# A change to a kernel

A Trainium2 kernel in Tile. Each change is traced through the code before it is run; then its result is given, and at the end why.

## The inputs

From the reference program:

~~~python
D_MODEL = 1024
BATCH = 1
SEQ = 1024
DEPTH = 2
N_EVEN = (DEPTH + 1) // 2
N_ODD = DEPTH // 2
ALPHA = (2 * DEPTH) ** 0.25
BETA = (8 * DEPTH) ** -0.25
LN_EPS = 1e-5
SC_WIDTH = D_MODEL
SC_KERNEL = 3
SSM_INNER = D_MODEL
SSM_HEADDIM = 64
SSM_HEADS = SSM_INNER // SSM_HEADDIM
SSM_GROUPS = 2
SSM_STATE = 128
SSM_CONV = 4
SSM_CHUNK = 128
SSM_XBC = SSM_INNER + 2 * SSM_GROUPS * SSM_STATE
MIX0_IN = 3 * SC_WIDTH + SSM_INNER + SSM_XBC + SSM_HEADS
MIX0_OUT = SC_WIDTH + SSM_INNER
FOX_HEADS = 16
FOX_HEADDIM = D_MODEL // FOX_HEADS
FOX_WIDTH = FOX_HEADS * FOX_HEADDIM
FOX_IN = 3 * FOX_WIDTH + FOX_HEADS
FOX_BLOCK = 128
D_FF = 2816
FFN_KERNEL = 3
kernel_name = 'hybrid_sconv_ssd_fox_deepnorm'
~~~

The reference program's inputs, by name, type and shape:

~~~text
x: float32 [1, 1024, 1024]
sc_ssm_w_in: float32 [1, 1024, 5648]
sc_conv_w: float32 [1, 3, 1024]
ssm_conv_w: float32 [1, 4, 1536]
ssm_conv_b: float32 [1, 1536]
ssm_dt_bias: float32 [1, 16]
ssm_a_log: float32 [1, 16]
ssm_d: float32 [1, 16]
ssm_norm_g: float32 [1, 1024]
sc_ssm_w_out: float32 [1, 2048, 1024]
fox_w_in: float32 [1, 1024, 3088]
fox_b_f: float32 [1, 16]
fox_w_out: float32 [1, 1024, 1024]
ffn_w_up: float32 [2, 1024, 5632]
ffn_conv_w: float32 [2, 3, 5632]
ffn_conv_b: float32 [2, 5632]
ffn_w_down: float32 [2, 2816, 1024]
ln_mix_g: float32 [2, 1024]
ln_mix_b: float32 [2, 1024]
ln_ffn_g: float32 [2, 1024]
ln_ffn_b: float32 [2, 1024]
~~~

## The kernel

This version passes the check below. Parts that the changes do not touch are left out, as marked.

~~~python
import math
from contextlib import ExitStack
from itertools import chain
import concourse.bass as bass
import concourse.tile as tile
from concourse import mybir
from concourse._compat import with_exitstack
from concourse.masks import make_identity
F32 = mybir.dt.float32
F32R = mybir.dt.float32r
BF16 = mybir.dt.bfloat16
AF = mybir.ActivationFunctionType
ALU = mybir.AluOpType
PSUM = bass.MemoryType.PSUM
DRAM = bass.MemoryType.DRAM
P = 128
L = 1024
D = 1024
NT = L // P
KD = D // P
NH = 16
DFF = 2816
NFF = DFF // P
ALPHA = 4.0 ** 0.25
EPS = 1e-5
MASKED = 1e38
LAG, VLAG = 2, 4
XLAG = 2
LEAD = 12
FILL, FILL7 = 36, 72
class Ring:
    def __init__(self, places):
        self.places, self.n = list(places), -1
    def __call__(self):
        self.n += 1
        return self.places[self.n % len(self.places)]
class Net:
    def __init__(self, ctx, tc, io):
        self.ctx, self.tc, self.nc, self.io = ctx, tc, tc.nc, io
        pool = lambda name, **k: ctx.enter_context(tc.tile_pool(name=name, **k))
        self.const = pool("const", bufs=1)
        self.xp = pool("xT", bufs=1)
        self.wp = pool("w", bufs=1)
        self.ps = pool("ps", bufs=1, space=PSUM)
        self.mm_next, self.after, self.late = 0, [], []
        self.low_engine = self.nc.vector
        self.dr = pool("dr", bufs=1, space=DRAM)
        self.small = pool("small", bufs=4)
        self.consts()
    def mm_ps(self):
        n, self.mm_next = self.mm_next, (self.mm_next + 1) % 3
        return self.ps.tile([P, L], F32, tag=f"mm{n}", name="mm")
    def sm_ps(self):
        return self.ps.tile([P, 512], F32, tag="sm", name="sm", bufs=2)
    def consts(self):
        nc, c, io = self.nc, self.const, self.io
        self.ident = c.tile([P, P], F32, name="ident")
        make_identity(nc, self.ident)
        self.tri = c.tile([P, P], F32, name="tri")
        nc.gpsimd.memset(self.tri, 1.0)
        nc.gpsimd.affine_select(out=self.tri, in_=self.tri, compare_op=ALU.is_ge, fill=0.0,
                                base=0, pattern=[[1, P]], channel_multiplier=-1)
        self.ones = c.tile([P, P], F32, name="ones")
        nc.gpsimd.memset(self.ones, 1.0)
        self.nhalf = c.tile([P, 16], F32, name="nhalf")
        nc.gpsimd.memset(self.nhalf, -0.5)
    def params(self):
        nc, c, io = self.nc, self.const, self.io
        def load(name, shape, src):
            t = c.tile(shape, F32, name=name)
            nc.sync.dma_start(t, src)
            return t
        self.ffn_cw = load("ffn_cw", [P, 2, 44, 3], io["ffn_conv_w"])
        self.ffn_cb = load("ffn_cb", [P, 2, 44], io["ffn_conv_b"])
        self.sc_cw = load("sc_cw", [P, 8, 3], io["sc_conv_w"])
        self.ssm_cw = load("ssm_cw", [P, 12, 4], io["ssm_conv_w"])
# ... lines 77 to 82 left out
        self.b_f = load("b_f", [P, NH], row(io["fox_b_f"]))
    def split(self, high, low, src, engine=None):
        self.nc.scalar.copy(high, src)
        (engine or self.nc.vector).tensor_sub(low, src, high.bitcast(F32))
    def raw(self, src):
        t = self.wp.tile([P, D], F32, tag="wraw", name="wraw", bufs=2)
        self.nc.sync.dma_start(t, src)
        return t
    def weight(self, src, into=None):
        h, l = into or [self.wp.tile([P, D], F32R, tag=t, name=t, bufs=2) for t in ("wh", "wl")]
        self.split(h, l, self.raw(src), self.low_engine)
        return h, l
    def pair(self, pool, tag, bufs):
        return [pool.tile([P, D], F32R, tag=tag + x, name=tag + x, bufs=bufs) for x in "hl"]
    def new_xT(self):
        self.xh = self.xp.tile([P, KD, L], F32R, tag="xh", name="xh")
        self.xl = self.xp.tile([P, KD, L], F32R, tag="xl", name="xl")
        self.fresh = 2
    def project(self, *srcs):
        nc = self.nc
        ws = [src if isinstance(src, (tuple, list)) else self.weight(src) for src in srcs]
        ps = [self.mm_ps() for _ in srcs]
        steps = [(half, k, t, n) for k in range(KD) for t in range(len(srcs)) for n in range(3) for half in range(2)]
        if self.fresh > 0:
            self.fresh -= len(srcs)
            steps.sort(key=lambda s: s[0])
        for half, k, t, n in steps:
            if half:
                while self.after:
                    self.after.pop(0)()
            h, l = ws[t]
            w, x = ((h, self.xh), (h, self.xl), (l, self.xh))[n]
            hs = slice(half * 512, half * 512 + 512)
            nc.tensor.matmul(ps[t][:, hs], lhsT=w[:, k * P:(k + 1) * P], rhs=x[:, k, hs],
                             start=(k == 0 and n == 0), stop=(k == KD - 1 and n == 2))
        return ps if len(srcs) > 1 else ps[0]
    def conv(self, out, ps, w, bias=None):
        nc = self.nc
        K = w.shape[-1]
        if bias is None:
            nc.scalar.activation(out, ps, AF.Copy, scale=w[:, K - 1:K])
        else:
            nc.scalar.activation(out, ps, AF.Identity, scale=w[:, K - 1:K], bias=bias)
        for s in range(1, K):
            nc.vector.scalar_tensor_tensor(out=out[:, s:], in0=ps[:, :L - s], scalar=w[:, K - 1 - s:K - s],
                                           in1=out[:, s:], op0=ALU.mult, op1=ALU.add)
    def big(self, pool, n, name, dtype=F32):
        return pool.tile([P, 2, L], dtype, tag=f"{pool.name}{n}", name=name)
    def two(self, *a):
        t = self.big(*a)
        return [t[:, 0, :], t[:, 1, :]]
    def new_combinations(self):
        flat = [self.xp.tile([P, KD, L], F32R, tag=t, name=t).rearrange("p k l -> p (k l)") for t in ("xh", "xl")]
        at = [f[:, n * 2048:(n + 1) * 2048] for f in flat for n in range(4)]
        at += [self.big(self.xe, n, "xc", F32R).rearrange("p k l -> p (k l)") for n in range(6)]
        at = [a.rearrange("p (k l) -> p k l", k=4) for a in at]
        self.xc = [(at[2 * m], at[2 * m + 1]) for m in range(7)]
    def to_xc(self, m, i, half):
        ps = self.sm_ps()
        for k in range(4):
            self.nc.tensor.transpose(ps[:, k * P:(k + 1) * P], half[:, k * P:(k + 1) * P], self.ident)
        ts = slice(i % 4 * P, i % 4 * P + P)
        h, l = self.xc[m]
        self.split(h[:, :, ts], l[:, :, ts], ps.rearrange("p (k t) -> p k t", k=4))
    def combine(self, i, r):
        V = self.nc.vector
        a, b = r[i], r[i + 4]
        lo, hi = slice(0, 512), slice(512, D)
        self.to_xc(2, i, b[:, hi])
        V.tensor_sub(a[:, lo], b[:, lo], a[:, lo])
        self.to_xc(3, i, a[:, lo])
        V.tensor_sub(b[:, lo], b[:, hi], b[:, lo])
        V.tensor_sub(a[:, hi], a[:, hi], b[:, hi])
        V.tensor_sub(b[:, hi], b[:, hi], a[:, lo])
        self.to_xc(4, i, b[:, hi])
        V.tensor_add(a[:, hi], a[:, hi], a[:, lo])
        self.late += [(5, i, b[:, lo]), (6, i, a[:, hi])]
    def late_combinations(self):
        while self.late:
            self.to_xc(*self.late.pop(0))
    def pair_a(self, a, ops):
        h, l = ops(), ops()
        self.split(h, l, a)
        return {n: (h[:, s], l[:, s]) for n, s in (("a11", slice(0, 512)), ("a12", slice(512, D)))}
    def pair_b(self, w, a, b, ops, sums):
        G = self.nc.gpsimd
        lo, hi = slice(0, 512), slice(512, D)
        s12, s34 = sums(), sums()
        G.tensor_tensor(s12[:, lo], b[:, lo], b[:, hi], op=ALU.add)
        G.tensor_tensor(s12[:, hi], s12[:, lo], a[:, lo], op=ALU.subtract)
        G.tensor_tensor(s34[:, lo], a[:, lo], b[:, lo], op=ALU.subtract)
        G.tensor_tensor(s34[:, hi], a[:, hi], s12[:, hi], op=ALU.subtract)
        def split(names, s):
            h, l = ops(), ops()
            self.split(h, l, s)
            w.update((n, (h[:, c], l[:, c])) for n, c in zip(names, (lo, hi)))
        split(("s1", "s2"), s12)
        bb = ops()
        self.split(bb[:, lo], bb[:, hi], b[:, hi])
        w["a22"] = bb[:, lo], bb[:, hi]
        yield
        split(("s3", "s4"), s34)
    def multiply(self, bank, w, m, more=False):
        x = self.xc[m]
        steps = [(k, n) for k in range(4) for n in range(3)]
        for k, n in steps:
            a, b = ((0, 0), (0, 1), (1, 0))[n]
            self.nc.tensor.matmul(bank, lhsT=w[a][:, k * P:(k + 1) * P], rhs=x[b][:, k, :],
                                  start=not more and (k, n) == steps[0], stop=(k, n) == steps[-1],
                                  skip_group_check=True)
    def pair_begin(self, w, c):
        xy = self.mm_ps()
        x, y = xy[:, :512], xy[:, 512:]
        self.multiply(x, w["a11"], 0)
        self.multiply(y, w["a12"], 1)
        self.nc.scalar.copy(c[:, 0, :], x)
        self.nc.vector.tensor_add(c[:, 0, :], c[:, 0, :], y)
        return x
    def pair_end(self, w, c, x, sixth_late):
# ... lines 202 to 204 left out
        def p5():
            self.multiply(z, w["s1"], 3)
            nc.scalar.copy(c[:, 3, :], z)
        def p7():
            self.multiply(v, w["s3"], 5)
            V.tensor_add(c[:, 3, :], c[:, 3, :], v)
        def p6():
            self.multiply(x, w["s2"], 4, more=True)
            nc.scalar.copy(c[:, 1:3, :], x.unsqueeze(1).broadcast_to([P, 2, 512]))
            V.tensor_add(c[:, 3, :], c[:, 3, :], x)
        def p3():
            self.multiply(z, w["s4"], 2, more=True)
# ... lines 217 to 219 left out
        V.tensor_add(c[:, 1:3, :], c[:, 1:3, :], zv.rearrange("p (a b) -> p a b", a=2))
    def down(self, ys, ws, evac, late=0, order=range(NT), lag=XLAG):
        nc = self.nc
        n = len(ys)
        blocks = [order[:3]] + [[i] for i in order[3:]] if late else [[i] for i in order]
        after = self.after
        for block in blocks:
            ps = {i: self.mm_ps() for i in block}
            for js in (range(n - late), range(n - late, n)):
                for i in block:
                    for j in js:
                        (yh, yl), (wh, wl) = ys[j], ws[j]
                        for m, (y, w) in enumerate(((yh, wh), (yh, wl), (yl, wh))):
                            for hs in (slice(0, 512), slice(512, D)):
                                nc.tensor.matmul(ps[i][:, hs], lhsT=y[:, i * P:(i + 1) * P], rhs=w[:, hs],
                                                 start=(j == 0 and m == 0), stop=(j == n - 1 and m == 2))
            while len(after) > lag - 1:
                after.pop(0)()
            after += [then for then in [evac(i, ps[i]) for i in block] if then]
# ... lines 239 to 252 left out
    def inv_sqrt(self, out, var, n):
        v = self.small.tile([P, n], F32, tag="isq", name="isq")
        self.nc.vector.tensor_scalar_add(v, var, EPS)
        self.nc.gpsimd.tensor_tensor(out, v, self.nhalf[:, :n], op=ALU.pow)
    def thin_weight(self, src, into):
        nc = self.nc
        raw = self.wp.tile([P, KD, P], F32, tag="wraw", name="wraw", bufs=2)
        nc.gpsimd.memset(raw, 0.0)
        nc.sync.dma_start(raw[:, :, :NH], src)
        self.split(*into, raw.rearrange("p k c -> p (k c)"))
        return into
    def token_major_16(self, ps, t):
        nc = self.nc
        nc.scalar.copy(t[:NH], ps[:NH])
        tp = self.sm_ps()
        for i in range(NT):
            nc.tensor.transpose(tp[:, i * NH:(i + 1) * NH], t[:NH, i * P:(i + 1) * P], self.ident[:NH, :NH])
        return tp
    def ln_params(self, pool, g, b, tag=None):
        t = [pool.tile([P, D], F32, name=n, **(dict(tag=tag, bufs=2) if tag else {})) for n in ("lng", "lnb")]
        for x, src in zip(t, (g, b)):
            self.nc.sync.dma_start(x, src.broadcast_to([P, D]))
        return t
    def layer_norm(self, r, ps, rsum, lg, lb, spare=None):
        nc, V = self.nc, self.nc.vector
        t = lambda name: self.small.tile([P, 1], F32, tag=name, name=name)
        nm, sq, rs = t("nm"), t("sq"), t("rs")
        V.tensor_scalar_mul(nm, rsum, -1.0 / D)
        squares, y = (ps, r) if spare is None else (spare, ps)
        nc.scalar.activation(squares, r, AF.Square, bias=nm, accum_out=sq)
        V.scalar_tensor_tensor(out=y, in0=r, scalar=nm, in1=lg, op0=ALU.add, op1=ALU.mult)
        V.tensor_scalar(sq, sq, 1.0 / D, EPS, op0=ALU.mult, op1=ALU.add)
        nc.gpsimd.tensor_tensor(rs, sq, self.nhalf[:, :1], op=ALU.pow)
        V.scalar_tensor_tensor(out=r, in0=y, scalar=rs, in1=lb, op0=ALU.mult, op1=ALU.add)
    def to_xT(self, i, r):
        nc = self.nc
        ts = slice(i * P, (i + 1) * P)
        for q in range(2):
            ps = self.sm_ps()
            for k in range(4):
                nc.tensor.transpose(ps[:, k * P:(k + 1) * P], r[:, (4 * q + k) * P:(4 * q + k + 1) * P], self.ident)
            ks = slice(4 * q, 4 * q + 4)
            self.split(self.xh[:, ks, ts], self.xl[:, ks, ts], ps.rearrange("p (k t) -> p k t", k=4))
    def ffn(self, layer, r, last):
        nc, tc, io = self.nc, self.tc, self.io
        xh, xl = self.xh, self.xl
        with tc.tile_pool(name=f"ffn{layer}", bufs=1) as fp:
            lg, lb = self.ln_params(fp, io["ln_ffn_g"][layer], io["ln_ffn_b"][layer])
            rsum = self.small.tile([P, NT], F32, tag="rsum", name="rsum", bufs=1)
            def up(j):
                t, begun = [], []
                if j == 0:
                    begun = self.project(*[io["ffn_w_up"][layer, c] for c in (j, NFF + j)])
                for c in (j, NFF + j):
                    ps = begun.pop(0) if begun else self.project(io["ffn_w_up"][layer, c])
                    a = fp.tile([P, L], F32, tag="ug", name="ug", bufs=4)
                    self.conv(a, ps, self.ffn_cw[:, layer, c], self.ffn_cb[:, layer, c:c + 1])
                    t.append(a)
                u, g = t
                nc.scalar.activation(g, g, AF.Silu)
                nc.vector.tensor_mul(u, u, g)
                h, l = self.pair(fp, "y", 4)
                self.split(h, l, u)
                return h, l
            spare = fp.tile([P, D], BF16, name="spare")
            ys = []
            groups = [range(g, g + 2) for g in range(0, NFF - 4, 2)] + [range(NFF - 4, NFF)]
            for group in groups:
                first, final = group[0] == 0, group[-1] == NFF - 1
                while len(ys) < min(group[-1] + 2, NFF):
                    ys.append(up(len(ys)))
                ws = []
                for n, j in enumerate(group):
                    into = self.pair(fp, "w", 3) if n < 3 else \
                        [fp.tile([P, D], F32R, tag="ug", name="w" + x, bufs=4) for x in "hl"]
                    ws.append(self.weight(io["ffn_w_down"][layer, j], into))
                if final and not last:
                    self.new_xT()
                def evac(i, ps):
                    nc.vector.scalar_tensor_tensor(out=r[i], in0=r[i], scalar=ALPHA if first else 1.0, in1=ps,
                                                   op0=ALU.mult, op1=ALU.add,
                                                   **({"accum_out": rsum[:, i:i + 1]} if final else {}))
                    if final:
                        self.layer_norm(r[i], ps, rsum[:, i:i + 1], lg, lb, spare if i > 4 else None)
                        if last:
                            nc.sync.dma_start(io["out"][i * P:(i + 1) * P, :], r[i])
                        else:
                            return lambda: self.to_xT(i, r[i])
                self.down([ys[j] for j in group], ws, evac, late=1 if final else 0)
    def ffn_pairs(self, layer):
        nc, tc, io = self.nc, self.tc, self.io
        V = nc.vector
        y_d = self.dr.tile([NFF, P, L], F32, name="y_d")
        ops = Ring(self.two(self.eb, 3, "wo", F32R))
        second = Ring([self.wp.tile([P, L], F32R, tag="wl", name="wo", bufs=2) for _ in range(2)])
        sums = Ring(self.two(self.eb, 2, "ws"))
        cs = Ring([self.big(self.eb, n, "c").rearrange("p k l -> p (k l)").rearrange("p (a b) -> p a b", a=4)
                   for n in range(2)])
        wide = {t: [self.wp.tile([P, L], F32, tag=t, name=n, bufs=2) for n in ns]
                for t, ns in (("wraw", ("wr", "wr")), ("wh", ("wr", "ug")), ("wl", ("ug", "ug")))}
        raws = Ring(wide["wraw"] + wide["wh"][:1])
        ug = Ring(wide["wh"][1:] + wide["wl"])
        def raw(c, t=None):
            t = raws() if t is None else t
            nc.sync.dma_start(t, io["ffn_w_up"][layer, c])
            return t
        def gate(j, c):
            flat = c.rearrange("p a b -> p (a b)")
            u, g = ug(), ug()
            for a, n, s in ((u, j, slice(0, L)), (g, NFF + j, slice(L, 2 * L))):
                self.conv(a, flat[:, s], self.ffn_cw[:, layer, n], self.ffn_cb[:, layer, n:n + 1])
            nc.scalar.activation(g, g, AF.Silu)
            V.tensor_mul(u, u, g)
            nc.sync.dma_start(y_d[j], u)
        a = [raw(0), raw(1)]
        w = [self.pair_a(t, o) for t, o in zip(a, (ops, second))]
        c = [cs(), cs()]
        third, last_of_half, fourth = self.after
        last_of_half()
        x = [self.pair_begin(w[0], c[0])]
        third()
        self.late_combinations()
        fourth()
        self.after.clear()
        self.late_combinations()
        ops.places += [self.rp.tile([P, L], F32R, tag=f"r{i}", name="wo") for i in (0, 4, 1, 5, 2, 6, 3, 7)]
        for _ in self.pair_b(w[0], a[0], raw(NFF), ops, sums):
            pass
        x.append(self.pair_begin(w[1], c[1]))
        then = self.pair_b(w[1], a[1], raw(NFF + 1), ops, sums)
        next(then)
        for j in range(NFF):
            if 2 <= j + 1 < NFF:
                a, b = raw(j + 1), raw(NFF + j + 1)
                w.append(self.pair_a(a, ops))
                then = self.pair_b(w[j + 1], a, b, ops, sums)
                next(then)
            self.pair_end(w[j], c[j], x[j], j == 0)
            next(then, None)
            if 2 <= j + 1 < NFF:
                c.append(cs())
                x.append(self.pair_begin(w[j + 1], c[j + 1]))
            gate(j, c[j])
        *staged, last = [self.wp.tile([P, D], F32, tag=t, name="raw", bufs=2) for t in ("wraw", "wraw", "wh", "wh")]
        staged = Ring(staged)
        rsum = self.small.tile([P, NT], F32, tag="rsum", name="rsum", bufs=1)
        spare = self.spare
        of = lambda pool, n: self.two(pool, n, "yw", F32R)
        fours = lambda a: [a[n:n + 4] for n in range(0, len(a), 4)]
        side = lambda: fours([t for n in range(6) for t in of(self.xe, n)] + of(self.eb, 0) + of(self.eb, 1))
        corner = lambda: [of(self.eb, 2) + of(self.eb, 3)]
        def centre(*tags):
            t = [self.xp.tile([P, KD, L], F32R, tag=t, name="yw" + t) for t in tags]
            return fours([a[:, k, :] for a in t for k in range(KD)])
        groups = [lambda: centre("xh", "xl"), side, lambda: centre("xh") + corner(), side,
                  lambda: centre("xl") + corner(), side]
        done = 0
        for n, places in enumerate(groups):
            begins, final = n == 0, n == len(groups) - 1
            ys, ws = [], []
            for place in places():
                for into, src in ((ys, y_d[done]), (ws, io["ffn_w_down"][layer, done])):
                    raw = staged()
                    nc.sync.dma_start(raw, src)
                    h, l = place[2 * (into is ws):][:2]
                    self.split(h, l, raw)
                    into.append((h, l))
                done += 1
            if begins:
                staged.places.append(last)
                r = [self.rp.tile([P, D], F32, tag=f"r{i}", name=f"r{i}") for i in range(NT)]
                for i in range(NT):
                    nc.sync.dma_start(r[i], self.x_d[i * P:(i + 1) * P, :])
            if final:
                lg, lb = self.two(self.eb, 2, "ln")
                nc.sync.dma_start(lg, io["ln_ffn_g"][layer].broadcast_to([P, D]))
                nc.sync.dma_start(lb, io["ln_ffn_b"][layer].broadcast_to([P, D]))
                self.new_xT()
            def evac(i, ps):
                V.scalar_tensor_tensor(out=r[i], in0=r[i], scalar=ALPHA if begins else 1.0, in1=ps,
                                       op0=ALU.mult, op1=ALU.add,
                                       **({"accum_out": rsum[:, i:i + 1]} if final else {}))
                if final:
                    self.layer_norm(r[i], ps, rsum[:, i:i + 1], lg, lb, spare if i > 4 else None)
                    return lambda: self.to_xT(i, r[i])
            self.down(ys, ws, evac, late=2 if begins else 1 if final else 0)
        assert done == NFF
        return r
    def mixer0(self):
        nc, tc, io = self.nc, self.tc, self.io
        V = nc.vector
        win = io["sc_ssm_w_in"]
        self.new_xT()
        self.fresh = 0
        first = []
        for k in range(KD):
            if k < 2:
                first.append(self.weight(win[32 + k]))
            raw = self.rp.tile([P, L], F32, tag=f"r{k}", name="xraw")
            nc.sync.dma_start(raw, io["xT"][k])
            self.split(self.xh[:, k, :], self.xl[:, k, :], raw)
        ya_d = self.dr.tile([8, P, L], F32, name="ya_d")
        acs_d = self.dr.tile([P, P], F32, name="acs_d")
        u_d = self.dr.tile([8, P, L], F32, name="u_d")
        self.x_d = self.dr.tile([L, D], F32, name="x_d")
        halves = lambda t: [t[:, :512], t[:, 512:]]
        cv = Ring(self.two(self.eb, 0, "cv"))
        if True:
            xs = [self.rp.tile([P, D], F32, tag=f"r{c}", name=f"xs{c}") for c in range(NT)]
            if True:
                rest = self.two(self.xe, 1, "Rx")
                rx, xdts = rest[:1], Ring(halves(rest[1]))
                bcs = self.two(self.xe, 2, "bc") + self.two(self.xe, 3, "bc")
                btoks = self.two(self.xe, 4, "btok")
                rest = self.two(self.xe, 5, "xy")
                xdds, yos = Ring(halves(rest[0])), Ring(halves(rest[1]))
                rest = self.two(self.eb, 2, "S")
                Ss = [Ring(halves(t)) for t in rest]
                rest = self.two(self.eb, 3, "sm")
# ... lines 472 to 486 left out
                ea = self.small.tile([P, NH], F32, tag="ea", name="ea", bufs=1)
# ... lines 488 to 533 left out
                def ssd(c, g):
# ... lines 535 to 540 left out
                    R = Rs()
# ... lines 542 to 570 left out
                    if c < NT - 1:
                        S = Ss[g]()
# ... lines 573 to 591 left out
            rstd = self.const.tile([P, 16], F32, name="rstd")
            def inv_rms(g, total):
                qps = self.sm_ps()
                for i in range(NT):
                    nc.tensor.matmul(qps[:, i:i + 1], lhsT=total[:, i * P:(i + 1) * P], rhs=self.ones[:, 0:1],
                                     start=True, stop=True)
                ms = self.small.tile([P, NT], F32, tag="ms", name="ms", bufs=1)
                V.tensor_scalar_mul(ms, qps[:, :NT], 1.0 / 512)
                self.inv_sqrt(rstd[:, g * NT:(g + 1) * NT], ms, NT)
# ... lines 601 to 619 left out
            r = [self.rp.tile([P, D], F32, tag=f"r{i}", name=f"r{i}") for i in range(NT)]
# ... lines 621 to 623 left out
            weights = lambda: [self.wp.tile([P, D], F32R, tag=t, name="yw", bufs=2) for t in ("wh", "wl")]
            rsum = self.small.tile([P, NT], F32, tag="rsum", name="rsum", bufs=1)
            x_d = self.x_d
            self.spare = self.eb.tile([P, D], BF16, tag="spare", name="spare")
            def operands(chunks, places, stage=self.raw):
                ys, ws = [], []
                for j, (y, w) in zip(chunks, places, strict=True):
                    h, l = y
                    raw = stage(ya_d[j] if j < 8 else u_d[j - 8])
                    if j < 8:
                        self.split(h, l, raw)
                    else:
                        gcol = self.norm_g[:, j - 8:j - 7]
                        nc.scalar.activation(h, raw, AF.Copy, scale=gcol)
                        V.scalar_tensor_tensor(out=l, in0=raw, scalar=gcol, in1=h.bitcast(F32),
                                               op0=ALU.mult, op1=ALU.subtract)
                    ys.append((h, l))
                    h, l = w
                    self.split(h, l, stage(io["sc_ssm_w_out"][j]))
                    ws.append((h, l))
                return ys, ws
            def evac(i, ps):
                if g == 0:
                    V.scalar_tensor_tensor(out=r[i], in0=r[i], scalar=ALPHA, in1=ps, op0=ALU.mult, op1=ALU.add)
                elif g < 3:
                    k = (g - 1) * NT + i
                    V.scalar_tensor_tensor(out=r[i], in0=ps, scalar=rstd[:, k:k + 1], in1=r[i],
                                           op0=ALU.mult, op1=ALU.add)
                else:
                    V.scalar_tensor_tensor(out=r[i], in0=r[i], scalar=1.0, in1=ps, op0=ALU.mult, op1=ALU.add,
                                           accum_out=rsum[:, i:i + 1])
                    self.layer_norm(r[i], ps, rsum[:, i:i + 1], lg, lb, self.spare if i in (3, 6, 7) else None)
                    nc.sync.dma_start(x_d[i * P:(i + 1) * P, :], r[i])
                    def then():
                        if i < 4:
                            self.to_xc(0, i, r[i][:, :512])
                            self.to_xc(1, i, r[i][:, 512:])
                        else:
                            self.combine(i - 4, r)
                    return then
            g = 0
            X, E = [lambda n, pool=pool: of(pool, n) for pool in (self.xe, self.eb)]
            places = [(X(0), X(1)), (X(2), X(3)), (X(4), X(5))]
            self.down(*operands(range(3), places), evac)
            inv_rms(1, total)
            g = 1
            centre = [self.xp.tile([P, KD, L], F32R, tag=t, name="yw" + t) for t in ("xh", "xl")]
            places = [([t[:, k, :] for t in centre], [t[:, k + 4, :] for t in centre]) for k in range(4)]
            self.down(*operands(range(8, 12), places), evac)
            g = 2
            places = [(X(0), X(1)), (X(2), X(3)), (X(4), X(5)), (E(0), E(1))]
            self.down(*operands(range(12, 16), places), evac)
            g = 3
            lg, lb = self.two(self.eb, 1, "ln")
            nc.sync.dma_start(lg, io["ln_mix_g"][0].broadcast_to([P, D]))
            nc.sync.dma_start(lb, io["ln_mix_b"][0].broadcast_to([P, D]))
            centre = [self.xp.tile([P, KD, L], F32, tag=t, name="raw" + t) for t in ("xh", "xl")]
            staged = Ring([t[:, k, :] for k in range(5) for t in centre])
            def stage(src):
                t = staged()
                nc.sync.dma_start(t, src)
                return t
            raws = [self.wp.tile([P, D], F32R, tag="wraw", name="yw", bufs=2) for _ in range(2)]
            places = [(E(3), raws), (E(2), weights()), (X(2), X(3)), (X(4), X(5)), (E(0), weights())]
            final = operands(range(3, 8), places, stage)
            self.new_combinations()
            self.down(*final, evac, late=3, order=[0, 4, 1, 5, 2, 6, 3, 7], lag=XLAG + 1)
        return r
    def attention(self, r_in):
        nc, tc, io = self.nc, self.tc, self.io
        V = nc.vector
        win = io["fox_w_in"]
        x_d = self.x_d
        o_d = self.o_d = self.dr.tile([8, P, L], F32, name="o_d")
        cum_d = self.dr.tile([NH, NT, P], F32, name="cum_d")
        for i in range(NT):
            nc.sync.dma_start(x_d[i * P:(i + 1) * P, :], r_in[i])
        with tc.tile_pool(name="fox", bufs=1) as fp:
            scratch = [t[:, n * P:(n + 1) * P] for t in
                       [self.rp.tile([P, L], F32, tag=f"r{k}", name="scratch") for k in (6, 7)] for n in range(5)]
            tmp = scratch.pop
            mask = tmp()
            nc.gpsimd.memset(mask, 0.0)
            nc.gpsimd.affine_select(out=mask, in_=mask, compare_op=ALU.is_ge, fill=MASKED,
                                    base=0, pattern=[[-1, P]], channel_multiplier=1)
            maskr = fp.tile([P, P], BF16, name="maskr")
            V.tensor_copy(maskr, mask)
            identr = fp.tile([P, P], BF16, name="identr")
            V.tensor_copy(identr, self.ident)
            fps = self.token_major_16(self.project(self.thin_weight(io["fox_w_f"], [self.wp.tile([P, D], F32R, tag=t, name=t, bufs=2) for t in ("wh", "wl")])), self.rp.tile([P, L], F32, tag="r5", name="t16"))
            fl = tmp()
            chead = lambda a: a.rearrange("p (c h) -> p c h", h=NH)
            V.tensor_add(chead(fl), chead(fps[:, :P]), self.b_f.unsqueeze(1).broadcast_to([P, NT, NH]))
            lp = self.log1p_exp_neg_abs(fl, [tmp() for _ in range(4)])
            V.tensor_scalar_min(fl, fl, 0.0)
# ... lines 719 to 740 left out
            def evacuations(pr, kind, n, ps):
                h = half[n]
                if n == 0:
                    if kind == "v":
                        tiles[pr, "v"] = fp.tile([P, NT, 2, P], F32R, tag="v", name="v", bufs=2)
                    elif kind == "k":
                        tiles[pr, "kl"] = [fp.tile([P, L], F32R, tag="kl", name="kl", bufs=3) for _ in range(2)]
                        tiles[pr, "kh"] = [fp.tile([P, L], F32R, tag="kh", name="kh", bufs=3) for _ in range(2)]
                    else:
                        tiles[pr, "q"] = [fp.tile([P, L], F32R, tag="q", name="q", bufs=3) for _ in range(2)]
                if kind == "v":
                    vc, v = fp.tile([P, 512], F32, tag="vc", name="vc", bufs=1), tiles[pr, "v"]
# ... lines 753 to 802 left out
            def rotating(name, slots):
                n = ring[name] = ring.get(name, -1) + 1
                pool, tag = slots[n % len(slots)]
                return pool.tile([P, L], F32, tag=tag, name=name)
            bias, probs, out = {}, {}, {}
            def scores(pr, e, i):
# ... lines 809 to 822 left out
                mn = self.small.tile([P, 1], F32, tag="mn", name="mn")
                V.tensor_tensor_reduce(out=s[:, :n], in0=wide[:, :n], in1=cb[:, :n], op0=ALU.add, op1=ALU.min,
                                       scale=1.0, scalar=3e38, accum_out=mn)
                sm = self.small.tile([P, 1], F32, tag="sum", name="sum", bufs=8)
# ... lines 827 to 830 left out
            def weigh(pr, e, i):
                g = i // 2
                if i % 2 == 0:
                    out[pr, e, g] = [self.rp.tile([P, 4, 256], F32R, tag=f"r{n}", name="p") if g % 2 == 0 else
                                     fp.tile([P, 4, 256], F32R, tag="p", name="p", bufs=4)
# ... lines 836 to 846 left out
            def values(pr, e, g):
                v = tiles[pr, "v"]
                pt = out.pop((pr, e, g))
                if (e, g) == (0, 0):
                    out[pr] = self.rp.tile([P, L], F32, tag="r6", name="o")
# ... lines 852 to 858 left out
                ot = fp.tile([64, 256], F32, tag="vc", name="ot", bufs=1)
# ... lines 860 to 868 left out
            def output_projection():
                yh, yl = [self.xp.tile([P, KD, L], F32R, tag=t, name="y" + t) for t in ("xh", "xl")]
# ... lines 871 to 877 left out
                for i in range(NT):
# ... lines 879 to 891 left out
                    if i in rests:
                        j = rests[i]
                        y, w = lefts[j] = places_of(j)
                        for into, src in ((y, o_d[j]), (w, io["fox_w_out"][j])):
                            raw = self.rp.tile([P, L], F32, tag="r7", name="late")
# ... lines 897 to 900 left out
            def places_of(j):
                own = lambda tag, bufs: fp.tile([P, L], F32R, tag=tag, name="late", bufs=bufs)
                weights = lambda: [self.wp.tile([P, D], F32R, tag=t, name="late", bufs=2) for t in ("wh", "wl")]
                if j == 4:
                    t = [own("q", 3), own("kh", 3)] + weights()
                elif j == 5:
                    v = fp.tile([P, 2, L], F32R, tag="v", name="late", bufs=2)
# ... lines 908 to 915 left out
            owed = 0
            def fill(until=None):
                nonlocal owed
                while (owed >= 1) if until is None else not until <= done:
                    next(steps, None)
                    owed -= 1
            for n in range(len(items) + VLAG):
                tasks, share = [], 0
                if n < len(items):
                    pr, e, i = items[n]
                    fill({(pr, kind, h) for kind in "kq" for h in range(1 + i // 4)})
                    if n == 0:
                        owed = LEAD
                    share = (FILL if pr < 7 else FILL7) * (i + 1) / 72
                    tasks.append(scores(pr, e, i))
                if 0 <= n - LAG < len(items):
                    tasks.append(weigh(*items[n - LAG]))
                if n >= VLAG and items[n - VLAG][2] % 2:
                    pr, e, i = items[n - VLAG]
                    fill({(pr, "v", h) for h in range(1 + i // 4)})
                    tasks.append(values(pr, e, i // 2))
                for task in tasks:
                    for part in task:
                        fill()
                        owed += share * part / len(tasks)
            for _ in steps:
                pass
            self.weight(io["fox_w_out"][7], lefts[7][1])
            ys, ws = zip(*(lefts[j] for j in range(4, 8)))
            r = [self.rp.tile([P, D], F32, tag=f"r{i}", name=f"r{i}") for i in range(NT)]
            for i in range(NT):
                nc.sync.dma_start(r[i], x_d[i * P:(i + 1) * P, :])
            lg, lb = [fp.tile([P, D], F32, tag=t, name=t) for t in ("s2", "cb1")]
            nc.sync.dma_start(lg, io["ln_mix_g"][1].broadcast_to([P, D]))
            nc.sync.dma_start(lb, io["ln_mix_b"][1].broadcast_to([P, D]))
            rsum = self.small.tile([P, NT], F32, tag="rsum", name="rsum", bufs=1)
            self.new_xT()
            def evac(i, ps):
                V.scalar_tensor_tensor(out=r[i], in0=r[i], scalar=1.0, in1=ps, op0=ALU.mult, op1=ALU.add,
                                       accum_out=rsum[:, i:i + 1])
                self.layer_norm(r[i], ps, rsum[:, i:i + 1], lg, lb)
                return lambda: self.to_xT(i, r[i])
            self.down(ys, ws, evac, late=1)
        return r
    def run(self):
        self.rp = self.ctx.enter_context(self.tc.tile_pool(name="r", bufs=1))
        with self.tc.tile_pool(name="xe", bufs=1) as self.xe, self.tc.tile_pool(name="eb", bufs=1) as self.eb:
            self.mixer0()
            r = self.ffn_pairs(0)
        r = self.attention(r)
        self.ffn(1, r, True)
@with_exitstack
def trunk(ctx, tc, io):
    Net(ctx, tc, io).run()
def _inputs(a):
    import numpy as np
    c = np.ascontiguousarray
    cols = lambda w: c(w.reshape(8, P, -1, P).transpose(2, 1, 0, 3).reshape(-1, P, D))
    rows = lambda w: c(w.reshape(-1, P, w.shape[-1]))
    by_ch = lambda w: c(w.reshape(-1, w.shape[-1] // P, P).transpose(2, 1, 0))
    thin = lambda w: c(w.reshape(8, P, NH).transpose(1, 0, 2))
    x = a["x"][0]
    w0, w1 = a["sc_ssm_w_in"][0], a["fox_w_in"][0]
# ... lines 979 to 1004 left out
def build(arrays):
    import concourse.bacc as bacc
    nc = bacc.Bacc("TRN2", target_bir_lowering=False, num_devices=1)
    io = {n: nc.dram_tensor(f"in_{n}", a.shape, mybir.dt.from_np(a.dtype), kind="ExternalInput").ap()
          for n, a in arrays.items()}
    io["out"] = nc.dram_tensor("out", (L, D), F32, kind="ExternalOutput").ap()
    with tile.TileContext(nc) as tc:
        trunk(tc, io)
    return nc
def kernel(**inputs):
    import numpy as np
    from concourse.bass_utils import run_bass_kernel_spmd
    arrays = _inputs({n: np.asarray(a) for n, a in inputs.items()})
    nc = build(arrays)
    r = run_bass_kernel_spmd(nc, [{f"in_{n}": a for n, a in arrays.items()}], core_ids=[0])
    return r.results[0]["out"].reshape(1, L, D)
~~~

## The check

Each version is built for the chip and then run in the instruction-level simulator with its race detector on. The run must end, and the outputs must be finite and agree with the reference within bounds. A version can fail by a data race, a semaphore race, a deadlock, NaN or inf, wrong values, a read of memory that it has not written, or a refusal by the build. The simulator fills memory that was never written with NaN and refuses most reads of bytes that still belong to an earlier tile. Tile gives a tile its slot at its first write; tiles of one tag take their slots in the order in which the code first writes them, while other ready work may be reordered; a deadlock over slots is found when the kernel is built.

## Change 1, to the kernel above

~~~diff
--- before.py
+++ after.py
@@ -42,7 +42,7 @@
         self.xp = pool("xT", bufs=1)
         self.wp = pool("w", bufs=1)
         self.ps = pool("ps", bufs=1, space=PSUM)
-        self.mm_next, self.after, self.late = 0, [], []
+        self.mm_next, self.after, self.late, self.xc = 0, [], [], []
         self.low_engine = self.nc.vector
         self.dr = pool("dr", bufs=1, space=DRAM)
         self.small = pool("small", bufs=4)
@@ -133,10 +133,12 @@
         return [t[:, 0, :], t[:, 1, :]]
     def new_combinations(self):
         flat = [self.xp.tile([P, KD, L], F32R, tag=t, name=t).rearrange("p k l -> p (k l)") for t in ("xh", "xl")]
-        at = [f[:, n * 2048:(n + 1) * 2048] for f in flat for n in range(4)]
-        at += [self.big(self.xe, n, "xc", F32R).rearrange("p k l -> p (k l)") for n in range(6)]
-        at = [a.rearrange("p (k l) -> p k l", k=4) for a in at]
-        self.xc = [(at[2 * m], at[2 * m + 1]) for m in range(7)]
+        self.add_combinations([f[:, n * 2048:(n + 1) * 2048] for f in flat for n in range(4)])
+    def side_combinations(self):
+        self.add_combinations([self.big(self.xe, n, "xc", F32R).rearrange("p k l -> p (k l)") for n in range(6)])
+    def add_combinations(self, places):
+        at = [a.rearrange("p (k l) -> p k l", k=4) for a in places]
+        self.xc += zip(at[::2], at[1::2])
     def to_xc(self, m, i, half):
         ps = self.sm_ps()
         for k in range(4):
@@ -154,9 +156,18 @@
         V.tensor_sub(b[:, lo], b[:, hi], b[:, lo])
         V.tensor_sub(a[:, hi], a[:, hi], b[:, hi])
         V.tensor_sub(b[:, hi], b[:, hi], a[:, lo])
-        self.to_xc(4, i, b[:, hi])
         V.tensor_add(a[:, hi], a[:, hi], a[:, lo])
+        if len(self.xc) > 4:
+            self.to_xc(4, i, b[:, hi])
+        else:
+            self.late.append((4, i, b[:, hi]))
         self.late += [(5, i, b[:, lo]), (6, i, a[:, hi])]
+    def combinations_of(self, i, r):
+        if i < 4:
+            self.to_xc(0, i, r[i][:, :512])
+            self.to_xc(1, i, r[i][:, 512:])
+        else:
+            self.combine(i - 4, r)
     def late_combinations(self):
         while self.late:
             self.to_xc(*self.late.pop(0))
@@ -293,56 +304,13 @@
                 nc.tensor.transpose(ps[:, k * P:(k + 1) * P], r[:, (4 * q + k) * P:(4 * q + k + 1) * P], self.ident)
             ks = slice(4 * q, 4 * q + 4)
             self.split(self.xh[:, ks, ts], self.xl[:, ks, ts], ps.rearrange("p (k t) -> p k t", k=4))
-    def ffn(self, layer, r, last):
-        nc, tc, io = self.nc, self.tc, self.io
-        xh, xl = self.xh, self.xl
-        with tc.tile_pool(name=f"ffn{layer}", bufs=1) as fp:
-            lg, lb = self.ln_params(fp, io["ln_ffn_g"][layer], io["ln_ffn_b"][layer])
-            rsum = self.small.tile([P, NT], F32, tag="rsum", name="rsum", bufs=1)
-            def up(j):
-                t, begun = [], []
-                if j == 0:
-                    begun = self.project(*[io["ffn_w_up"][layer, c] for c in (j, NFF + j)])
-                for c in (j, NFF + j):
-                    ps = begun.pop(0) if begun else self.project(io["ffn_w_up"][layer, c])
-                    a = fp.tile([P, L], F32, tag="ug", name="ug", bufs=4)
-                    self.conv(a, ps, self.ffn_cw[:, layer, c], self.ffn_cb[:, layer, c:c + 1])
-                    t.append(a)
-                u, g = t
-                nc.scalar.activation(g, g, AF.Silu)
-                nc.vector.tensor_mul(u, u, g)
-                h, l = self.pair(fp, "y", 4)
-                self.split(h, l, u)
-                return h, l
-            spare = fp.tile([P, D], BF16, name="spare")
-            ys = []
-            groups = [range(g, g + 2) for g in range(0, NFF - 4, 2)] + [range(NFF - 4, NFF)]
-            for group in groups:
-                first, final = group[0] == 0, group[-1] == NFF - 1
-                while len(ys) < min(group[-1] + 2, NFF):
-                    ys.append(up(len(ys)))
-                ws = []
-                for n, j in enumerate(group):
-                    into = self.pair(fp, "w", 3) if n < 3 else \
-                        [fp.tile([P, D], F32R, tag="ug", name="w" + x, bufs=4) for x in "hl"]
-                    ws.append(self.weight(io["ffn_w_down"][layer, j], into))
-                if final and not last:
-                    self.new_xT()
-                def evac(i, ps):
-                    nc.vector.scalar_tensor_tensor(out=r[i], in0=r[i], scalar=ALPHA if first else 1.0, in1=ps,
-                                                   op0=ALU.mult, op1=ALU.add,
-                                                   **({"accum_out": rsum[:, i:i + 1]} if final else {}))
-                    if final:
-                        self.layer_norm(r[i], ps, rsum[:, i:i + 1], lg, lb, spare if i > 4 else None)
-                        if last:
-                            nc.sync.dma_start(io["out"][i * P:(i + 1) * P, :], r[i])
-                        else:
-                            return lambda: self.to_xT(i, r[i])
-                self.down([ys[j] for j in group], ws, evac, late=1 if final else 0)
-    def ffn_pairs(self, layer):
+    def ffn_pairs(self, layer, last):
         nc, tc, io = self.nc, self.tc, self.io
         V = nc.vector
         y_d = self.dr.tile([NFF, P, L], F32, name="y_d")
+        if len(self.xc) == 4:
+            self.side_combinations()
+            self.spare = self.eb.tile([P, D], BF16, tag="spare", name="spare")
         ops = Ring(self.two(self.eb, 3, "wo", F32R))
         second = Ring([self.wp.tile([P, L], F32R, tag="wl", name="wo", bufs=2) for _ in range(2)])
         sums = Ring(self.two(self.eb, 2, "ws"))
@@ -427,16 +395,21 @@
                 lg, lb = self.two(self.eb, 2, "ln")
                 nc.sync.dma_start(lg, io["ln_ffn_g"][layer].broadcast_to([P, D]))
                 nc.sync.dma_start(lb, io["ln_ffn_b"][layer].broadcast_to([P, D]))
-                self.new_xT()
+                if not last:
+                    self.new_xT()
             def evac(i, ps):
                 V.scalar_tensor_tensor(out=r[i], in0=r[i], scalar=ALPHA if begins else 1.0, in1=ps,
                                        op0=ALU.mult, op1=ALU.add,
                                        **({"accum_out": rsum[:, i:i + 1]} if final else {}))
                 if final:
                     self.layer_norm(r[i], ps, rsum[:, i:i + 1], lg, lb, spare if i > 4 else None)
-                    return lambda: self.to_xT(i, r[i])
+                    if last:
+                        nc.sync.dma_start(io["out"][i * P:(i + 1) * P, :], r[i])
+                    else:
+                        return lambda: self.to_xT(i, r[i])
             self.down(ys, ws, evac, late=2 if begins else 1 if final else 0)
         assert done == NFF
+        self.xc = []
         return r
     def mixer0(self):
         nc, tc, io = self.nc, self.tc, self.io
@@ -654,13 +627,7 @@
                                            accum_out=rsum[:, i:i + 1])
                     self.layer_norm(r[i], ps, rsum[:, i:i + 1], lg, lb, self.spare if i in (3, 6, 7) else None)
                     nc.sync.dma_start(x_d[i * P:(i + 1) * P, :], r[i])
-                    def then():
-                        if i < 4:
-                            self.to_xc(0, i, r[i][:, :512])
-                            self.to_xc(1, i, r[i][:, 512:])
-                        else:
-                            self.combine(i - 4, r)
-                    return then
+                    return lambda: self.combinations_of(i, r)
             g = 0
             X, E = [lambda n, pool=pool: of(pool, n) for pool in (self.xe, self.eb)]
             places = [(X(0), X(1)), (X(2), X(3)), (X(4), X(5))]
@@ -687,6 +654,7 @@
             places = [(E(3), raws), (E(2), weights()), (X(2), X(3)), (X(4), X(5)), (E(0), weights())]
             final = operands(range(3, 8), places, stage)
             self.new_combinations()
+            self.side_combinations()
             self.down(*final, evac, late=3, order=[0, 4, 1, 5, 2, 6, 3, 7], lag=XLAG + 1)
         return r
     def attention(self, r_in):
@@ -949,21 +917,25 @@
             nc.sync.dma_start(lg, io["ln_mix_g"][1].broadcast_to([P, D]))
             nc.sync.dma_start(lb, io["ln_mix_b"][1].broadcast_to([P, D]))
             rsum = self.small.tile([P, NT], F32, tag="rsum", name="rsum", bufs=1)
-            self.new_xT()
+            self.new_combinations()
             def evac(i, ps):
                 V.scalar_tensor_tensor(out=r[i], in0=r[i], scalar=1.0, in1=ps, op0=ALU.mult, op1=ALU.add,
                                        accum_out=rsum[:, i:i + 1])
                 self.layer_norm(r[i], ps, rsum[:, i:i + 1], lg, lb)
-                return lambda: self.to_xT(i, r[i])
-            self.down(ys, ws, evac, late=1)
-        return r
+                nc.sync.dma_start(x_d[i * P:(i + 1) * P, :], r[i])
+                return lambda: self.combinations_of(i, r)
+            self.down(ys, ws, evac, late=1, order=[0, 4, 1, 5, 2, 6, 3, 7], lag=XLAG + 1)
     def run(self):
         self.rp = self.ctx.enter_context(self.tc.tile_pool(name="r", bufs=1))
-        with self.tc.tile_pool(name="xe", bufs=1) as self.xe, self.tc.tile_pool(name="eb", bufs=1) as self.eb:
+        pools = lambda n: (self.tc.tile_pool(name=f"xe{n}", bufs=1), self.tc.tile_pool(name=f"eb{n}", bufs=1))
+        xe, eb = pools(0)
+        with xe as self.xe, eb as self.eb:
             self.mixer0()
-            r = self.ffn_pairs(0)
-        r = self.attention(r)
-        self.ffn(1, r, True)
+            r = self.ffn_pairs(0, False)
+        self.attention(r)
+        xe, eb = pools(1)
+        with xe as self.xe, eb as self.eb:
+            self.ffn_pairs(1, True)
 @with_exitstack
 def trunk(ctx, tc, io):
     Net(ctx, tc, io).run()
~~~

### Trace

1. The hunks in order.
 - `__init__` adds `self.xc = []`.
 - `new_combinations` is divided: eight places in the `xh`/`xl` slots, and `side_combinations` with six in `self.xe`. `add_combinations` appends pairs.
 - `combine` moves `to_xc(4, ...)` below the last add, or defers it. `combinations_of` is the old closure.
 - `ffn` is deleted. `ffn_pairs` gains `last`, fills in missing side places and a `spare`, writes `out` when last, and empties `self.xc`.
 - `mixer0` calls the two halves in turn.
 - `attention` ends with combinations, stores to `x_d`, a new order and `lag=3`.
 - `run` opens `xe0`/`eb0`, then `xe1`/`eb1` after attention.

2. Pair numbering. Old: `at` had 8 flat places, then 6 side places, and `self.xc[m] = (at[2m], at[2m+1])`. New: 8 places through `zip(at[::2], at[1::2])` give m = 0..3 (xh: 0 and 1; xl: 2 and 3), then 6 give m = 4..6. A list accepts `+=` from a zip. Counts: mixer0 ends at 7; `ffn_pairs(0)` resets to 0; attention makes 4; `ffn_pairs(1)` sees `len(self.xc) == 4` and reaches 7. In layer 0 the test is false, so `self.spare` from mixer0 stands.

3. Does moving or deferring combination 4 change its value? It reads `b[:, hi]`, last written by `V.tensor_sub(b[:, hi], b[:, hi], a[:, lo])`. The following add writes only `a[:, hi]`. Entries 5 and 6 read `b[:, lo]` and `a[:, hi]` in final form. The values are unchanged, provided the r slots survive until the flush; step 5 takes that up.

4. Does `third, last_of_half, fourth = self.after` find three entries in layer 1? With `late=1`, the blocks are [0,4,1], [5], [2], [6], [3], [7], and `len(after) > lag - 1` means more than 2.
 - First block: starting empty, it adds three.
 - [5]: pops 0's closure, two left, adds one, three.
 - [2]: pops 4's. [6]: pops 1's. [3]: pops 5's. [7]: pops 2's, leaving 6, 3, 7.
 Leftovers from earlier work would not alter the end: each later block trims to 2 and adds 1. So third is `combine(2)`, last_of_half fills `to_xc(0/1, 3)`, fourth is `combine(3)`. Within each pair, i precedes i+4: 0 before 4, 1 before 5, 2 before 6, 3 before 7. No combine overwrites an r[i] before its `to_xc(0)` and `to_xc(1)`.

5. Is any combination read before all its columns are written?
 - xc[0] and xc[1]: columns 0, 1, 2 in `down`, column 3 in `last_of_half()`, before `pair_begin(w[0], c[0])`.
 - xc[2] and xc[3]: combine 0 and 1 in `down`, 2 by `third()`, 3 by `fourth()`.
 - xc[4]: combine 0 and 1 ran at length 4, so `late` holds (4,0),(5,0),(6,0),(4,1),(5,1),(6,1). `third()` runs at length 7, writes (4,2) at once and appends (5,2),(6,2). `late_combinations()` empties these. `fourth()` writes (4,3), and the second flush does (5,3),(6,3).
 The first `pair_end` comes later. `ops.places += [...]` is also after both flushes, so r0..r7 are not retaken earlier in code order. All 28 column sets are written first.

6. Do the xh/xl places collide with operands of attention's last `down`? Its ys and ws are `lefts[4..7]`, part of `places_of` being left out. The previous text called `new_xT()` at this same point and wrote both slots from `to_xT` in mid-`down`, while later blocks still read ys. Operands there would have shared these slots before the change too. `output_projection`'s yh and yl are drained by `for _ in steps: pass`.

7. Could the new order stall on r? Block 4 now comes second, so r[4] is needed early. All eight r loads are traced before `lg` and `lb` on sync, and evac(0) already needs `lg`. Printed operand places are fox and wp tags. The unseen places cannot decide this.

8. DRAM. `nc.sync.dma_start(x_d[...], r[i])` follows the layer norm's last write of r[i]; a combine overwrites r[i] later, and Tile tracks that write after read. x_d rows were read into r before. Layer 1 reloads r from `self.x_d`, now holding the normalized input, with ALPHA in group 0: right for the residual. `y_d` is made twice under one tag in a pool with `bufs=1`; layer 0's last reads are of the first one. They occur before attention in code order, so nothing later needs it.

9. Pools and space. `big` builds tags from `pool.name`, so `xe0` and `xe1` are consistent in every printed use. Layer 1 needs xe 6 × 8 KiB, eb 4 × 8 KiB, and spare 2 KiB: the same tags as in phase 0, beside the same outer pools, with fox closed. The sum is no larger than phase 0's. Do deferred closures touch fox tiles after its close? They touch r, xh/xl, `ident`, sm PSUM and xe1 only; `lg` and `lb` were consumed inside evac. Pool memory passes on through the dependencies Tile tracks.

10. wp slots. `second` takes two wl tiles, written by `pair_a` for w[1]; the wide `ug` tiles come later under that tag. Attention's wh/wl operands finish with its `down`, before these in code order. raw(0) and raw(1) need wraw, free after the staging split.

11. Layer indices and layout. Deleted `ffn` used `ffn_w_up[layer, c]` as eight k blocks of 128 columns. `pair_a` takes columns 0..511 as k = 0..3 and 512..1023 as k = 4..7 of the same chunk, and the sums are formed on the device. Parts of `_inputs` and `pair_end` are left out, but the layer index enters only through io and the convolution parameters, all using `layer`. `pair_b` uses GpSimd on SBUF only, which the Trainium skill's PSUM page requires.

12. The tail. With `last`, no `new_xT()`; evac starts the `out` DMA and returns None, which the `if then` filter drops. `self.after` was cleared earlier, so nothing is owed. `spare` exists in eb1 for i > 4. Attention returns nothing, and `run` discards it.

13. PSUM. The three mm tags rotate as in layer 0, and multiply opens each bank's group by the same flags. In attention the block of three uses all mm tags, whose tiles free in evac; the combinations' transposes use only sm's two slots. No bank is shared by live tiles.

14. Weighing: the riskiest new access is the deferred read of r by (4,i), (5,i), (6,i) across the pool change, closed by both `late_combinations()` calls preceding the r-slot reuse. No fault follows from the printed lines. The residual risk lies in unseen operand places and in accuracy with both layers using combinations. The forecast is that the version should pass.

Verdict before the run: it passes the check (chance of passing: 86 in 100).

### Result

The version deadlocked.

~~~text
DeadlockException: Deadlock detected!
Tile ywxh_3875 (needed by I-3879, InstActivation from kernel.py::610) is waiting for a slot of tag 'xh' of pool 'xT' (bufs=1); all of that tag's slots are held by xh_93.
Tile wraw_3885 (needed by I-3886, InstDMACopy from kernel.py::89) is waiting for a slot of tag 'wraw' (without tag= or offset=, a tile's tag is its name) of pool 'w' (bufs=2); all of that tag's slots are held by wraw_3877, wraw_3881.
If the tiles on a line above must be live at the same time, raise bufs= for their tag or give some of them another tag.
  line 990, in kernel: nc = build(arrays)
  line 983, in build: with tile.TileContext(nc) as tc:
~~~

## Trying a fix

The first line has `ywxh_3875`, mixer0's centre tile, waiting for the `xh` slot of `xh_93`, evidently the tile of mixer0's `new_xT()`. The second follows: `wraw_3877` and `wraw_3881` feed splits into `ywxh`, so `wraw_3885` waits. `xh_93` is held because it is still read later. In `ffn_pairs`, `*staged, last = [...]` rebinds the new parameter `last` to a `wh` tile, which is true. In layer 0 `if not last: self.new_xT()` is therefore skipped, and `evac` stores to `out` instead of returning `to_xT`. Attention's `project` then reads the old `self.xh`, after `ywxh` in code order. The added test `if not last:` sets it off. The flag must survive, so the staging tile gets another name at both uses; this mends both tests.

~~~diff
--- before.py
+++ after.py
@@ -362,5 +362,5 @@
                 x.append(self.pair_begin(w[j + 1], c[j + 1]))
             gate(j, c[j])
-        *staged, last = [self.wp.tile([P, D], F32, tag=t, name="raw", bufs=2) for t in ("wraw", "wraw", "wh", "wh")]
+        *staged, extra = [self.wp.tile([P, D], F32, tag=t, name="raw", bufs=2) for t in ("wraw", "wraw", "wh", "wh")]
         staged = Ring(staged)
         rsum = self.small.tile([P, NT], F32, tag="rsum", name="rsum", bufs=1)
@@ -388,5 +388,5 @@
                 done += 1
             if begins:
-                staged.places.append(last)
+                staged.places.append(extra)
                 r = [self.rp.tile([P, D], F32, tag=f"r{i}", name=f"r{i}") for i in range(NT)]
                 for i in range(NT):
~~~

With `last` a boolean throughout, layer 0 makes a fresh `xh`/`xl` pair and fills it through `to_xT`, so attention no longer reads `xh_93`, and only layer 1 writes `out`. The rename adds no tile and no bytes. What remains is what the deadlock hid: left-out operand places in attention, the slots of layer 1 and accuracy with combinations in both layers. The printed lines show no second fault, so passing is likely. Chance of passing: 86 in 100.

The patched version passed the check.

The pass confirms that the rebound `last` was the whole fault the check could see, and that no slot, space or accuracy fault lay behind it; the patched version was not run on a chip. The rename cures the fault and gives up nothing of the change: both layers still use the combinations, and no order or tile is added. The two hunks are one rename and were tested together.

## Why change 1 failed

A Python assignment to a parameter's name, an unpacking included, replaces the argument for the rest of the call and for closures that read it later. A tile of a tag holds its slot until its last access. A reader traced behind the next tile of a one-slot tag therefore closes a cycle if it has to wait for work that itself waits for that next tile. The first rule is Python's, the second shows in the message and the code.

Before the change `ffn_pairs` had no parameter `last`, and layer 0's final group made its `xh` and `xl` tiles and returned `to_xT` without a test of that name.

On a chip. The build stops while the instructions are being ordered, so no program exists and nothing reaches a chip.

The trace in hindsight. Step 12 went wrong: "With `last`, no `new_xT()`; evac starts the `out` DMA". It took `last` to be the argument for the whole function and looked only at layer 1, where the argument `True` and a tile give the same branch. Layer 0 was never run through these lines with the value current there. The kernel listing prints the clue earlier in the same function, in lines that the change's diff leaves alone and does not show: `*staged, last = ...`, then `staged.places.append(last)`.

Step 1 named the new parameter without searching the body for other bindings. No step asked who writes `self.xh` before attention's `project`. Step 14's "No fault follows from the printed lines" is false too: the printed unpacking and the new branches were enough to find it, and the risk it named, in unseen operand places and accuracy, was not the one that struck. Step 6 discussed the `xh` slots only at attention's end. The counts in steps 2, 4 and 5 hold on recount, and the patched version keeps them.

To carry over. When a change adds a parameter to a long existing function, search the body for assignments to that name, unpackings included, and evaluate each new branch for every caller's value. Where a branch skips making a tile, find which older tile its later readers then keep alive.
